# A change to a kernel

A Trainium2 kernel in Tile. Each change is traced through the code before it is run; then its result is given, and at the end why.

## The inputs

From the reference program:

~~~python
D_MODEL = 1024
BATCH = 1
SEQ = 256
DEPTH = 2
PLE_DIM = 256
HEAD_DIM = 128
MIX_WIDTH = D_MODEL
N_HEADS_A = MIX_WIDTH // (2 * HEAD_DIM)
A_QK_DIM = HEAD_DIM // 2
A_V_DIM = HEAD_DIM
N_HEADS_B = MIX_WIDTH // (2 * HEAD_DIM)
N_HEADS_C = MIX_WIDTH // HEAD_DIM
ROPE_THETA = 500000.0
ROPE_FRACTION = 4
QBLK = 128
DILATED_PATTERNS = ((128, 1), (512, 4), (2048, 16))
FORGET_BIAS_INIT = 2.0
RMS_EPS = 1e-6
N_EVEN = (DEPTH + 1) // 2
N_ODD = DEPTH // 2
A_QK_WIDTH = N_HEADS_A * 2 * A_QK_DIM
A_V_WIDTH = N_HEADS_A * A_V_DIM
B_WIDTH = N_HEADS_B * HEAD_DIM
EVEN_IN = 2 * A_QK_WIDTH + A_V_WIDTH + 3 * B_WIDTH + N_HEADS_B + MIX_WIDTH
ODD_IN = 4 * MIX_WIDTH
GRID_W = 64
CTX_LEN = 256
HEAD_DIM_2 = 64
A_HEADS = (D_MODEL // HEAD_DIM_2) // 2
A_KV_HEADS = 2
A_WIDTH = A_HEADS * HEAD_DIM_2
B_HEADS = (D_MODEL // HEAD_DIM_2) // 2
B_WIDTH_2 = B_HEADS * HEAD_DIM_2
DECAY_LORA = 64
ICLR_LORA = 64
GATE_LORA = 128
C_HEADS = D_MODEL // HEAD_DIM_2
C_KV_HEADS = 4
def setup_inputs(seed=0):
    out = dict(first_inputs(seed))
    for name, value in second_inputs(seed + 1).items():
        if name != "x":
            out[name + "_2"] = value
    return out
def setup_inputs(seed=0):
    import zlib
    import numpy as np
    out = dict(_drawn_inputs(seed))
    spreads = {}
    factors = {'norm_g': 4.308,
     'b_forget': 64.0,
     'qn_a': 8.0,
     'kn_a': 8.0,
     'qn_b': 8.0,
     'kn_b': 8.0,
     'lam_q1': 8.0,
     'lam_q2': 2.767,
     'subln_g': 8.0,
     'qn_c': 8.0,
     'kn_c': 8.0,
     'b_mod_2': 11.476,
     'q_gain_2': 64.0,
     'k_gain_2': 64.0,
     'rwkv_w2_2': 5.659,
     'rwkv_a0_2': 3.381,
     'rwkv_a2_2': 2.744,
     'rwkv_k_k_2': 64.0,
     'rwkv_k_a_2': 59.576,
     'rwkv_gn_w_2': 64.0,
     'rwkv_gn_b_2': 64.0,
     'sink_2': 177.449,
     'ctx_2': 5.187,
     'c_ctx_2': 5.608,
     'ffn_in_2': 4.73,
     'ffn_out_2': 4.756,
     'rwkv_r_k_2': 8.0,
     'odd_w_in_2': 8.0,
     'odd_w_out_2': 8.0}
    for name, (base, spread) in spreads.items():
        noise = np.random.default_rng([zlib.crc32(name.encode()), seed]).standard_normal(out[name].shape)
        drawn = base * np.exp(spread * noise) if base else spread * noise
        out[name] = __import__('jax').numpy.asarray(drawn.astype(out[name].dtype))
    for name, factor in factors.items():
        out[name] = (out[name] * factor).astype(out[name].dtype)
    return out
~~~

## The kernel

This version passes the check below. Parts that the changes do not touch are left out, as marked.

~~~python
import functools
import itertools
import math
from contextlib import ExitStack
import numpy as np
import concourse.bass as bass
import concourse.tile as tile
from concourse import mybir
from concourse._compat import with_exitstack
F32 = mybir.dt.float32
F32R = mybir.dt.float32r
AF = mybir.ActivationFunctionType
ALU = mybir.AluOpType
AX = mybir.AxisListType
PSUM = bass.MemoryType.PSUM
NEG = -1.0e30
NS = 4
# ... lines 18 to 25 stand in the diff
WARM = 0
EN = 3
# ... lines 28 to 35 stand in the diff
        0.00027424818836152554, 5.3182982810540125e-05, 1.031338433676865e-05],
    16: [1.0, 0.44036662578582764, 0.193922758102417, 0.08539710938930511, 0.03760603442788124,
         0.016560440883040428, 0.007292666472494602, 0.0032114458736032248, 0.0014142137952148914,
         0.0006227726116776466, 0.00027424818836152554, 0.00012076977145625278, 5.3182982810540125e-05,
         2.3420014258590527e-05, 1.031338433676865e-05, 4.54167093266733e-06],
}
@with_exitstack
def kernel_body(ctx: ExitStack, tc: tile.TileContext, A: dict, out: bass.AP, taps=None):
    nc = tc.nc
    V, S, E = nc.vector, nc.scalar, nc.tensor
    taps = taps or {}
    cpool = ctx.enter_context(tc.tile_pool(name="cpool", bufs=1))
    sm = ctx.enter_context(tc.tile_pool(name="sm", bufs=3))
    uid = [0]
    def nm(s):
        uid[0] += 1
        return f"{s}_{uid[0]}"
    psum, pstack = {}, []
    def open_psum(**conf):
        cm = tc.tile_pool(name=nm("pp"), bufs=1, space=PSUM)
        pool = cm.__enter__()
        pstack.append(cm)
        for tag, n in conf.items():
            psum[tag] = (pool, n)
    def close_psum():
        pstack.pop().__exit__(None, None, None)
    def pst(tag):
        pool, n = psum[tag]
        return pool.tile([128, 512], F32, tag=tag, name=nm(tag), bufs=n)
    MAIN = dict(mm=3, sc=2, tr=1, po=1, wm=1)
    def small(n, tag="s"):
        return sm.tile([128, n], F32, tag=f"{tag}{n}", name=nm("s"))
    def const(name, pool=cpool, tag=None, queue=nc.sync):
        src = A[name]
        t = pool.tile(list(src.shape), F32, tag=tag or name, name=nm(name))
        queue.dma_start(out=t, in_=src)
        return t
    def tap(name, src):
        if name in taps:
            nc.sync.dma_start(out=taps[name], in_=src)
    def r32(ap):
        return ap.bitcast(F32)
    def f32r(ap):
        return ap.bitcast(F32R)
    def split(hi, lo, src):
        S.copy(out=hi, in_=src)
        V.tensor_tensor(out=lo, in0=src, in1=r32(hi), op=ALU.subtract)
# ... lines 83 to 86 left out
    def wload(src, whole=False, raw=None):
# ... lines 88 to 92 left out
        split(hi[:, :n], lo[:, :n], raw[:, :n])
        return (hi, lo, raw) if whole else (hi, lo)
    def mm3(ps, ah, al, bh, bl, first, last):
        E.matmul(out=ps, lhsT=ah, rhs=bh, start=first, stop=False)
        E.matmul(out=ps, lhsT=ah, rhs=bl, start=False, stop=False)
        E.matmul(out=ps, lhsT=al, rhs=bh, start=False, stop=last)
# ... lines 99 to 105 left out
    def stt(o, a, s, b, op0, op1):
        V.scalar_tensor_tensor(out=o, in0=a, scalar=s, in1=b, op0=op0, op1=op1)
    def rsq(o, src, mul, eps, post=None, tag="q"):
# ... lines 109 to 118 left out
        else:
            stt(o, r, post, t, ALU.mult, ALU.mult)
# ... lines 121 to 127 left out
    def open_x():
        nonlocal xres
        xpool[0] = tc.tile_pool(name=nm("xr"), bufs=1, side="right")
# ... lines 131 to 136 left out
    def open_half(i, width=512):
        cm = tc.tile_pool(name=nm("xp"), bufs=1, side="right")
# ... lines 139 to 147 left out
    def close_half(i):
        halves.pop(i).__exit__(None, None, None)
    wpool = [None] * 5
    def open_w():
        wpool[0] = tc.tile_pool(name=nm("wp"), bufs=1, side="right")
# ... lines 153 to 155 left out
    def open_wm(bufs=4):
        wpool[4] = bufs
        wpool[2] = tc.tile_pool(name=nm("wm"), bufs=1, side="right")
# ... lines 159 to 165 left out
    raws = []
    for k in range(0, 8, 2):
        nc.sync.dma_start(out=xres[:, k:k + 2, 0:256], in_=A["xT"][:, k:k + 2])
        if len(raws) < RW:
            raws.append(wraw(A["w_in_even"][4, k // 2]))
# ... lines 171 to 179 left out
        ps = pst(tag)
# ... lines 181 to 197 left out
        ps = pst("sc")
# ... lines 199 to 203 left out
    mods, mpool = {}, [None]
    md = ctx.enter_context(tc.tile_pool(name="md", bufs=1))
    def vectors(l):
        m = cpool.tile([128, 9, 8, 2], F32, tag=f"mod{l}", name=nm("mod"))
        mods[l] = m
        bm = md.tile([128, 72], F32, tag="bm", name=nm("bm"))
        nc.sync.dma_start(out=bm, in_=A["b_mod"][l])
        return m, bm
    def modulation_first():
        m, bm = vectors(0)
        cc = md.tile([128, 8, 2], F32, tag="cc", name=nm("cc"))
        nc.sync.dma_start(out=cc, in_=A["cvec"])
# ... lines 216 to 219 left out
        mods["bm"] = bm
        ps = pst("wm")
        for hf in range(2):
            for c in range(6):
                for g in range(2):
                    raw = wpool[3].tile([128, 4, 256], F32, tag="mraw", name=nm("raw"), bufs=wpool[4])
                    nc.sync.dma_start(out=raw.rearrange("p a b -> p (a b)"), in_=A["w_mod0"][6 * hf + c, g])
# ... lines 227 to 229 left out
                    if hf * c * g < 5:
                        yield
# ... lines 232 to 244 left out
        yield
    def modulation(l, rs):
        if l in mods:
            m, bm = mods[l], mods["bm"]
# ... lines 249 to 252 left out
        raws = []
        def load(n):
            if n < len(work):
                r, q, k = work[n]
                raw = wpool[3].tile([128, 1024], F32, tag="mraw", name=nm("raw"), bufs=wpool[4])
                nc.sync.dma_start(out=raw, in_=A["w_mod"][l, 3 * r + q, k])
                raws.append(raw)
        for n in range(MA):
            load(n)
        for n, (r, q, k) in enumerate(work):
# ... lines 263 to 268 left out
            raw = raws.pop(0)
            for v in range(nv):
# ... lines 271 to 273 left out
                else:
                    stt(acc[:, v], raw, c, acc[:, v], ALU.mult, ALU.add)
            if k == 7:
# ... lines 277 to 281 left out
                if q == 2:
                    yield
                    row = wpool[3].tile([128, 512], F32, tag="row", name=nm("row"), bufs=1)
                    p = slice(0, 64 * nv)
# ... lines 286 to 291 left out
                    for v in range(nv):
                        for hf in range(2):
                            h = slice(4 * hf, 4 * hf + 4)
# ... lines 295 to 298 left out
            yield
    stream = [iter(())]
    fills = [0, 0, 0]
    rate = list(FT)
    def fill(n=1):
        for _ in range(n):
            next(stream[0], None)
    def weave(*gens):
        live = [[iter(g), n] for g, n in gens]
        while live:
            for x in list(live):
                for _ in range(x[1]):
                    if next(x[0], x) is x:
                        live.remove(x)
                        break
    def merge(order, *gens):
        for i in order:
            next(gens[i], None)
            yield
        for g in gens:
            yield from g
    def drain():
        for _ in stream[0]:
            pass
    def rope_tables(pool, half):
# ... lines 324 to 326 left out
        nc.sync.dma_start(out=posi, in_=A["positions"])
# ... lines 328 to 330 left out
        for t in range(2):
# ... lines 332 to 334 left out
            for shift, add in ((0.25, math.pi / 2), (0.0, 0.0)):
# ... lines 336 to 343 left out
                stt(r, n, -c1, ang, ALU.mult, ALU.add)
                stt(r, n, -c2, r, ALU.mult, ALU.add)
                stt(r, n, -c3, r, ALU.mult, ALU.add)
# ... lines 347 to 354 left out
    def gain_tables(pool, gain, cs, half):
        d = gain.shape[-1]
        res = []
        for t in range(2):
            cos, sin = cs[t]
            C = pool.tile([128, d], F32, tag=nm("C"), name=nm("C"))
# ... lines 361 to 364 left out
            stt(Z[:, 0:half], gain[:, half:2 * half], -1.0, sin, ALU.mult, ALU.mult)
# ... lines 366 to 368 left out
    def first_norm(wk, l, hook=None):
        for k in range(8):
            g = ng[:, l, k:k + 1]
            S.activation(out=xh[k][:, 0:256], in_=xres[:, k, 0:256], func=AF.Copy, scale=g)
            stt(xl[k][:, 0:256], xres[:, k, 0:256], g, r32(xh[k][:, 0:256]), ALU.mult, ALU.subtract)
            if hook:
                hook(k)
        return sumsq(wk, slice(0, 256))
    def proj_tok(src, ntok, width=512, kper=2, tok0=0, pre=()):
        pss = [pst("mm" if t < 3 else "sc")[:, :width] for t in range(ntok)]
        for g in range(8 // kper):
# ... lines 380 to 382 left out
            for j in range(kper):
                k = g * kper + j
                for t in range(ntok):
                    sl = slice((tok0 + t) * 128, (tok0 + t + 1) * 128)
                    w = slice(j * width, (j + 1) * width)
                    mm3(pss[t], xh[k][:, sl], xl[k][:, sl], hi[:, w], lo[:, w], k == 0, k == 7)
        return pss
    def projections(w, seq, pre=()):
        for n, c in enumerate(seq):
            pss = proj_tok(w[c], 2, pre=pre)
            pre = [wload(w[seq[n + 1]][g]) for g in range(PRE)] if n + 1 < len(seq) else ()
            yield pss
    def qk_heads(wk, ps, rstd, G, rope, gain, post, dst):
# ... lines 396 to 408 left out
        if rope is not None:
            C, Z = rope
# ... lines 411 to 418 left out
        else:
            for g in range(G):
                stt(yg[:, g], xg[:, g], rs[:, g:g + 1], gain, ALU.mult, ALU.mult)
        transpose4(dst, [y[:, j * 128:(j + 1) * 128] for j in range(4)], lambda o, s: acopy(o, s.rearrange("p (j t) -> p j t", j=4)))
    def out_proj(*a, **k):
        for _ in out_steps(*a, **k):
            pass
    def out_steps(src, kt, mh, ml, evac, ahead=None, k0=0):
        for m in range(8):
# ... lines 428 to 433 left out
            for k in range(kt):
                w = slice(k * 128, (k + 1) * 128)
                mm3(ps[:, :n], hi[:, w], lo[:, w], mh[k], ml[k], k == 0, k == kt - 1)
            evac(m, ps[:, :n])
            yield
    def gate_out(o_sb, zs, hf):
        for q in range(2):
            def cp(_, s, q=q):
                hi, lo = (t[:, :, 256 + q * 128:384 + q * 128] for t in xb[hf])
                split(hi, lo, s.rearrange("p (j t) -> p j t", j=4))
            for hh in (0, 1):
                c = slice(hf * 512 + hh * 256, hf * 512 + hh * 256 + 256)
# ... lines 446 to 461 left out
        ps = pst("tr")
# ... lines 463 to 469 left out
    def even_layer(l):
        with tc.tile_pool(name=nm("ev"), bufs=1) as pk, tc.tile_pool(name=nm("evw"), bufs=2) as wk:
            pre = []
            def hook(k):
                n = k // 2
                if k % 2 and n < len(raws):
                    pre.append(wload(A["w_in_even"][4, n], raw=raws[n]))
# ... lines 477 to 479 left out
            def difference():
# ... lines 481 to 485 left out
                stt(lam[:, 0:1], le[:, 1:2], -1.0, le[:, 0:1], ALU.mult, ALU.add)
                ts(lam[:, 1:2], lam[:, 0:1], -1.0, -lam_init)
            w = A["w_in_even"]
# ... lines 489 to 491 left out
            def qk(c, G, rope, gain, post):
                dst = pk.tile([128, 4, 256], F32, tag=f"qk{c}", name=nm("qk"))
                pss = next(proj)
# ... lines 495 to 497 left out
            def vals(c):
                dst = pk.tile([128, 2, 512], F32, tag=f"v{c}", name=nm("v"))
                pss = next(proj)
# ... lines 501 to 512 left out
            for h in range(4):
                for q in range(2):
                    n = 128 * (q + 1)
                    pz = []
                    for j in range(2):
                        hb = slice(64 * j, 64 * j + 64)
# ... lines 519 to 526 left out
                    stt(pz[0][0][:, :n], pz[0][0][:, :n], r1, pz[1][0][:, :n], ALU.mult, ALU.add)
# ... lines 528 to 532 left out
                    pv(wk, pz[0][0], n, va, slice(h * 128, (h + 1) * 128), oA)
            wfh = pk.tile([128, 32], F32R, tag="wfh", name="wfh")
            wfl = pk.tile([128, 32], F32R, tag="wfl", name="wfl")
            split(wfh, wfl, wf)
            pf = pst("sc")
            for k in range(8):
                f = slice(4 * k, 4 * k + 4)
                mm3(pf[0:4, 0:256], wfh[:, f], wfl[:, f], xh[k][:, 0:256], xl[k][:, 0:256], k == 0, k == 7)
# ... lines 541 to 548 left out
            for t in range(2):
                stt(f[:, t], pft[:, 4 * t:4 * t + 4], rstd[:, t:t + 1], bfor, ALU.mult, ALU.add)
# ... lines 551 to 565 left out
            for hp in range(2):
# ... lines 567 to 570 left out
                for j in range(2):
                    h = 2 * hp + j
                    for q in range(2):
                        stt(biasB[:, q, h], pc[:, j * 256:(j + 1) * 256], cq[:, q, h:h + 1], cmask[:, q], ALU.add, ALU.add)
# ... lines 575 to 578 left out
            for h in range(4):
                for q in range(2):
                    o = o_sb[:, q, h * 128:(h + 1) * 128]
                    i = 2 * h + q
                    stt(o, o, ors[:, i:i + 1], subln, ALU.mult, ALU.mult)
            for h in range(4):
                for q in range(2):
# ... lines 586 to 593 left out
                    pv(wk, p, n, vb, slice(h * 128, (h + 1) * 128), oB)
            for c in range(2):
                pss = next(proj)
# ... lines 597 to 599 left out
            mix_out(A["w_out_even"])
    def odd_layer(l):
        with tc.tile_pool(name=nm("od"), bufs=1) as pk, tc.tile_pool(name=nm("odw"), bufs=2) as wk:
# ... lines 603 to 607 left out
            w = A["w_in_odd"]
# ... lines 609 to 611 left out
            for hf in range(2):
                vt = pk.tile([128, 2, 512], F32, tag=f"v{hf}", name=nm("v"))
                pss = next(proj)
# ... lines 615 to 617 left out
                for c, rope, post in ((hf, tq, 128 ** -0.5), (2 + hf, tk, None)):
                    dst = pk.tile([128, 4, 256], F32, tag=f"qk{c}", name=nm("qk"))
                    pss = next(proj)
# ... lines 621 to 623 left out
                for h in range(4):
                    for q in range(2):
# ... lines 626 to 634 left out
                        pv(wk, p, n, vt, slice(h * 128, (h + 1) * 128), oC)
            for c in range(2):
                pss = next(proj)
# ... lines 638 to 640 left out
            mix_out(A["w_out_odd"])
    def ple(l, en=None):
        with tc.tile_pool(name=nm("pl"), bufs=1) as pk, tc.tile_pool(name=nm("plw"), bufs=2) as wk:
            pT = pk.tile([128, 2, 256], F32, tag="pT", name=nm("pT"))
            nc.sync.dma_start(out=pT, in_=A["pT"][l])
            ph = pk.tile([128, 2, 256], F32R, tag="ph", name=nm("ph"))
            pl_ = pk.tile([128, 2, 256], F32R, tag="pl", name=nm("pl"))
            split(ph, pl_, pT)
            emb = pk.tile([128, 8, 256], F32, tag="emb", name=nm("emb"))
            for g in range(2):
                hi, lo = wload(A["w_ple"][l, g])
                for j in range(4):
                    ps = pst("mm")
                    for k in range(2):
                        w = slice((2 * j + k) * 128, (2 * j + k + 1) * 128)
                        mm3(ps[:, :256], hi[:, w], lo[:, w], ph[:, k], pl_[:, k], k == 0, k == 1)
                    vcopy(emb[:, 4 * g + j], ps[:, :256])
            for k in range(8):
                split(xh[k][:, 0:256], xl[k][:, 0:256], xres[:, k, 0:256])
# ... lines 660 to 663 left out
            def ev(m, ps):
                sg = wk.tile([128, 256], F32, tag="sg", name=nm("sg"))
                S.activation(out=sg, in_=ps, func=AF.Sigmoid)
                tt(sg, sg, emb[:, m], ALU.mult)
                tt(xres[:, m, 0:256], sg, xres[:, m, 0:256], ALU.add)
            out_proj(A["w_ple_gate"][l], 8, [a[:, 0:256] for a in xh], [a[:, 0:256] for a in xl], ev)
# ... lines 670 to 673 left out
    class Entry:
        def __init__(self, l, i, T, tags=("sc", "sc", "sc", "sc"), ahead=True):
            self.cm = tc.tile_pool(name=nm("en"), bufs=1, side="right")
# ... lines 677 to 685 left out
            vcopy(self.bz[:, :, 0:2], mods[l][:, i])
        def tile(self, tag, n, bufs=1):
            return (self.left or self.wk).tile([128, n], F32, tag=tag, name=nm(tag), bufs=bufs)
        def raw(self, k, vs):
            m, i = mods[self.l], self.i
            for v in vs:
                c, s = slice(v * 256, v * 256 + 256), m[:, i + 1, k, v:v + 1]
                S.activation(out=xh[k][:, c], in_=xres[:, k, c], func=AF.Copy, scale=s)
                stt(xl[k][:, c], xres[:, k, c], s, r32(xh[k][:, c]), ALU.mult, ALU.subtract)
            self.square(k, slice(vs[0] * 256, vs[-1] * 256 + 256))
# ... lines 696 to 704 left out
        def last(self, k):
            x = xres[:, k, 0:256]
            self.square(k, slice(0, 256))
# ... lines 708 to 725 left out
        def norm(self, k):
            m, i, T = mods[self.l], self.i, self.T
            x, y = self.tile("nx", 512, 2), self.tile("ny", 512, 2)
            tt(x[:, :T], xres[:, k, :T], (self.ps if k < EN else self.rb)[:, :T], ALU.mult)
            for v in range(T // 256):
                c = slice(v * 256, v * 256 + 256)
                S.activation(out=y[:, c], in_=x[:, c], func=AF.Identity, scale=m[:, i + 1, k, v:v + 1], bias=m[:, i, k, v:v + 1])
            split(xh[k][:, :T], xl[k][:, :T], y[:, :T])
        def norm_half(self, k, v):
            m, i, c = mods[self.l], self.i, slice(v * 256, v * 256 + 256)
            y, b = self.tile("ny", 256, 3), m[:, i, k, v:v + 1]
            stt(y, xres[:, k, c], m[:, i + 1, k, v:v + 1], self.ps[:, 0:256], ALU.mult, ALU.mult)
            S.activation(out=xh[k][:, c], in_=y, func=AF.Identity, bias=b)
            stt(xl[k][:, c], y, b, r32(xh[k][:, c]), ALU.add, ALU.subtract)
        def products(self, ws):
            T = self.T
            pss = [pst("mm")[:, :T] for _ in ws]
            for k in range(8):
                f = slice(k * 128, (k + 1) * 128)
                for ps, (hi, lo, raw) in zip(pss, ws):
                    mm3(ps, hi[:, f], lo[:, f], xh[k][:, :T], xl[k][:, :T], k == 0, k == 7)
                if k == KT:
                    self.total()
                if k == KB:
                    ps = pst(self.tags[1])
                    for n, w in enumerate(ws):
# ... lines 752 to 756 left out
                    acopy(row[:, :128 * len(ws)], ps[:, :128 * len(ws)])
# ... lines 758 to 760 left out
            for n in range(len(ws)):
                E.matmul(out=ps[:, 2 * n:2 * n + 2], lhsT=row[:, n * 128:(n + 1) * 128], rhs=msel[:, 0:2], start=True, stop=True)
            self.add = small(6, "bs")
            vcopy(self.add[:, :2 * len(ws)], ps[:, :2 * len(ws)])
# ... lines 765 to 776 left out
    for k in range(8):
        nc.sync.dma_start(out=xres[:, k, 256:512], in_=A["ctxT"][:, k])
# ... lines 779 to 782 left out
    def resid(l, i, T):
        m = mods[l]
        def ev(k, ps):
            for v in range(T // 256):
                c = slice(v * 256, v * 256 + 256)
                stt(xres[:, k, c], ps[:, c], m[:, i, k, v:v + 1], xres[:, k, c], ALU.mult, ALU.add)
        return ev
    def also(ev, en, n=8):
        def both(k, ps):
# ... lines 792 to 794 left out
            elif not en.ahead:
                en.square(k, slice(0, en.T))
            elif k < n:
                en.raw(k, tuple(range(en.T // 256)))
# ... lines 799 to 801 left out
    def ffn(l, s, T, en, nxt, store=None):
        with tc.tile_pool(name=nm("ff"), bufs=1) as pk, tc.tile_pool(name=nm("ffw"), bufs=2) as wk:
# ... lines 804 to 806 left out
            for part, (f0, nf) in enumerate(FF_PARTS):
                if part == 0:
                    cm = tc.tile_pool(name=nm("ffe"), bufs=1)
                    en.left = cm.__enter__()
                    ws = [wload(A["ffn_in"][l, s, u // 2, u % 2], True) for u in range(2 if T == 512 else 3)]
                    pss = en.products(ws)
                    for k in range(EN):
                        en.norm(k)
                    g, up = en.tile("fg", 512), en.tile("fu", 512)
                    gate1 = wk.tile([128, 512], F32, tag="fg", name=nm("fg")) if len(ws) > 2 else None
                    for ps, x in zip(pss, (g, up, gate1)):
                        tt(x[:, :T], ps, en.rb[:, :T], ALU.mult)
                    for v in range(T // 256):
                        c = slice(v * 256, v * 256 + 256)
                        S.activation(out=g[:, c], in_=g[:, c], func=AF.Silu, bias=en.add[:, v:v + 1])
                        stt(g[:, c], up[:, c], en.add[:, 2 + v:3 + v], g[:, c], ALU.add, ALU.mult)
                        if gate1 is not None:
                            S.activation(out=gate1[:, c], in_=gate1[:, c], func=AF.Silu, bias=en.add[:, 4 + v:5 + v])
                    split(hh[:, 0, :T], hl[:, 0, :T], g[:, :T])
# ... lines 826 to 829 left out
                for j in range(1 - min(part, 1), nf):
                    pss = []
                    first = gate1 if part == 0 and j == 1 else None
                    for u in range(2):
                        if u == 0 and first is not None:
                            continue
                        hi, lo = wload(A["ffn_in"][l, s, f0 + j, u])
                        fill(fills[2])
                        ps = pst("mm")
                        for k in range(8):
                            w = slice(k * 128, (k + 1) * 128)
                            mm3(ps[:, :T], hi[:, w], lo[:, w], xh[k][:, :T], xl[k][:, :T], k == 0, k == 7)
# ... lines 842 to 847 left out
                    split(hh[:, j, :T], hl[:, j, :T], g[:, :T])
                src = A["ffn_out8"][l, s] if part == 0 else A["ffn_out7"][l, s, part - 1]
# ... lines 850 to 877 left out
    def gqa(get, units, store, sink=None, mask=None, tags=("sc", "tr", "po")):
        for q, kv, nk, qS, K, vt in units:
            N = nk * 128
            if True:
# ... lines 882 to 884 left out
                def score(i):
# ... lines 886 to 888 left out
                    c = slice(i, i + 1)
# ... lines 890 to 909 left out
                if sink is None:
                    score(0)
                    for i in range(4):
# ... lines 913 to 915 left out
                        yield
                else:
                    for i in range(4):
                        score(i)
                        yield
# ... lines 921 to 924 left out
                    if q == 1:
                        S.activation(out=se, in_=nmx, func=AF.Exp)
                        stt(den, se, sink[2], den, ALU.mult, ALU.add)
                    V.reciprocal(out=rz, in_=den)
                    for i in range(4):
                        turn(i)
                        yield
# ... lines 932 to 937 left out
                yield
# ... lines 939 to 953 left out
    def even_mixer(l, en):
        T = 512
        close_psum()
        with tc.tile_pool(name=nm("em"), bufs=1) as pk, tc.tile_pool(name=nm("rf"), bufs=2) as fp, \
                tc.tile_pool(name=nm("emd"), bufs=1, space=bass.MemoryType.DRAM) as dp:
# ... lines 959 to 962 left out
            D = dict(q=dram("qd", 4, 8, 128), k=dram("kd", 4, 512), vv=dram("vvd", 4, 128), o=dram("oTd", 8, 512), g=dram("gd", 4, 512), x=en.store, f=dram("fd", 12, 512), lo=dram("lod", 3, 512), v=dram("vd", 4, 512))
            rc = const("rcols", pk)
            C = {n: const(n, pk) for n in ("rwkv_wa", "rtri", "gmask", "tmask", "eye2", "sgn")}
# ... lines 966 to 977 left out
            for n, un in enumerate(order):
                un["dq"], un["dy"], un["u"], un["up"] = dq[n % NS], dy[n % NS], n % 2, n % 4 // 2
# ... lines 980 to 984 left out
            def shift(j, x, f):
                S.activation(out=f, in_=x, func=AF.Copy, scale=c0[:, j:j + 1])
                f2, x2 = f.rearrange("p (s t) -> p s t", s=2), x.rearrange("p (s t) -> p s t", s=2)
                stt(f2[:, :, 1:256], x2[:, :, 0:255], mu[:, 0, j:j + 1], f2[:, :, 1:256], ALU.mult, ALU.add)
                stt(f2[:, :, 0:255], x2[:, :, 1:256], mu[:, 1, j:j + 1], f2[:, :, 0:255], ALU.mult, ALU.add)
# ... lines 990 to 994 left out
            with tc.tile_pool(name=nm("emn"), bufs=1) as wk:
                en.left = wk
                pss = en.products([wload(A["even_r"][12 + j], True) for j in range(2)])
                for k in range(EN):
                    en.norm(k)
                for j in range(2):
                    z, f = en.tile("fu", 512), en.tile("fg", 512, 2)
                    tt(z, pss[j], en.rb, ALU.mult)
                    for v in range(2):
                        c = slice(v * 256, v * 256 + 256)
# ... lines 1005 to 1008 left out
                pre = {14: wload(A["even_r"][14]), 4: wload(A["even_r"][4])} if GA[0][0] == "l" else {}
                prek = [wload(A["even_kv"][g]) for g in range(2)] if GA[0][0] == "k" else ()
                preq = [wload(A["even_q"][0])] if GA[1][0] == "q" else ()
# ... lines 1012 to 1015 left out
            C["up"], C["us"] = [held[0].__enter__(), None], held[1].__enter__()
            with tc.tile_pool(name=nm("ga"), bufs=1) as ga, tc.tile_pool(name=nm("emw"), bufs=2) as wk:
# ... lines 1018 to 1040 left out
                def do_k(_):
                    pss = proj_tok(A["even_kv"], 4, 256, 4, pre=prek)
# ... lines 1043 to 1057 left out
                def do_q(_):
                    pss = proj_tok(A["even_q"], 4, pre=preq)
# ... lines 1060 to 1073 left out
                def shifted(j):
                    hi, lo = pre.pop(j, None) or wload(A["even_r"][j])
                    ps = pst("mm")
                    for k in range(8):
                        w = slice(k * 128, (k + 1) * 128)
                        mm3(ps, hi[:, w], lo[:, w], xh[k], xl[k], k == 0, k == 7)
                    return shift(j, ps, wk.tile([128, 512], F32, tag="rf", name=nm("rf"), bufs=3))
                def do_l(_):
                    low(2, shifted(14))
                def do_r(f):
                    kf = shifted(4 + f)
                    rf = shifted(f)
                    sq = wk.tile([128, 512], F32, tag="qs", name=nm("sq"))
                    S.activation(out=sq, in_=kf, func=AF.Square, scale=rc[:, 0, f:f + 1])
                    rk = wk.tile([128, 512], F32, tag="qy", name=nm("rkr"))
                    stt(rk, rf, rc[:, 2, f:f + 1], kf, ALU.mult, ALU.mult)
                    ps = pst("fr")
                    for i, x in enumerate((sq, rk)):
                        for t in range(4):
                            c = 8 * i + 2 * t
                            E.matmul(out=ps[:, c:c + 2], lhsT=x[:, t * 128:(t + 1) * 128], rhs=hsel, start=True, stop=True)
                    vcopy(bon[:, :, 2 * f:2 * f + 2], ps[:, 8:16].rearrange("p (t a) -> p t a", t=4))
                    rs = small(8, "kkrs")
                    rsq(rs, ps[:, 0:8], 1.0, 1e-6, tag="kk")
                    ps = pst("fr")
                    for t in range(4):
                        rb = wk.tile([128, 2, 64], F32, tag="rb", name=nm("rb"))
                        vcopy(rb, bc(rs[:, 2 * t:2 * t + 2], 64))
                        E.matmul(out=ps[:, t * 128:(t + 1) * 128], lhsT=rb.rearrange("p a b -> p (a b)"), rhs=ident, start=True, stop=True)
                    kk = wk.tile([128, 512], F32, tag="kk", name=nm("kk"), bufs=1)
                    stt(kk, kf, rc[:, 0, f:f + 1], ps, ALU.mult, ALU.mult)
                    for i, x in enumerate((rf, kf, kk)):
                        nc.sync.dma_start(out=D["f"][:, 4 * i + f], in_=x)
                units = [rwkv_in(fp, C, D, un) for un in order]
                def front(u):
                    next(units[u])
                def back(u):
                    order[u].update(next(units[u]))
                def solve(u):
                    rwkv_solve(C, order[u])
                def do_v(f):
                    vf = shifted(8 + f)
                    stage(D["v"][:, :, f * 128:(f + 1) * 128], 4, [vf[:, t * 128:(t + 1) * 128] for t in range(4)])
                do = dict(k=do_k, q=do_q, l=do_l, r=do_r, v=do_v, f=front, b=back, s=solve)
                for what, n in GA:
                    do[what](n)
            close_psum()
            close_w()
            close_half(1)
            close_half(0)
            open_psum(gg=1, m=2, y=1, sc=1, tr=1)
            atto = []
            rwkv(C, D, order, (front, back, solve), bon, yac, attended(l, C, D, fp, atto))
            return mixed(l, D, yac, atto, held)
    def attended(l, C, D, fp, atto):
        up, us = C["up"][0], C["us"]
        def cut(pool, tag, *shape):
# ... lines 1131 to 1152 stand in the diff
            yield
        for m in range(EARLY):
# ... lines 1155 to 1165 stand in the diff
        with tc.tile_pool(name=nm("rk"), bufs=1) as pk:
            eye2 = C["eye2"]
            C["lw"] = []
            for n in range(2):
                C["lw"].append([pk.tile([128, 4, 4, 64], F32, tag=f"lw{n}{ch}", name=nm("lw")) for ch in range(2)])
                for ch in range(2):
                    nc.gpsimd.memset(C["lw"][n][ch], 0.0)
            si = []
            for n in range(2):
                x = pk.tile([128, 2, 2, 4, 64], F32, tag=f"si{n}", name=nm("si"))
                nc.gpsimd.memset(x, 0.0)
                for par in range(2):
                    hb = half(1 - par)
                    for d in range(2):
                        acopy(x[hb, d, par], eye2[hb].unsqueeze(1).to_broadcast([64, 4, 64]))
                si.append(x)
            with tc.tile_pool(name=nm("ru"), bufs=2) as up, tc.tile_pool(name=nm("rw"), bufs=1) as wk, tc.tile_pool(name=nm("at"), bufs=1) as ap:
                stream[0] = merge(ORDER, iter(()), even_attention(D, ap, ("sc", "tr", "tr")))
                C["up"][1], C["wk"] = up, wk
                tm = gate_consts(D, pk)
                side = iter(())
                def steps(p):
                    tiles = ((2, 3), (0, 1))[p // 2]
                    z = {(un["d"], un["t"]): un["z"] for un in order[4 * (p // 2):2 * p + 2]}
                    for n in (0, 1) if p % 2 == 0 else (2, 3):
                        yield from rwkv_step(n, tiles, z, si, yac)
                ahead = 2
                for n in range(8 + ahead):
                    rate[:] = FE.get(n, FT)
                    if n == 8:
                        stream[0] = itertools.chain(stream[0], early)
                    if n < 8:
                        for do, what in zip((back, front, solve), "bfs"):
                            u = n + 2 * (what == "f")
                            if u < 8 and (what, u) not in GA:
                                do(u)
                    if n >= ahead:
                        u = n - ahead
                        for _ in rwkv_maps(C, D, order[u]):
                            fill(rate[3])
                            next(side, None)
                        if u % 2:
                            for _ in steps(u // 2):
                                fill(rate[4])
                            if u == 3:
                                side = itertools.chain(*(g for t in (2, 3) for g in (gates(D, bon, tm, t), readout(D, tm, t, yac[:, t % 2], True))),
                                                       *(gates(D, bon, tm, t) for t in (0, 1)))
                for _ in side:
                    fill(FR)
                drain()
    def mixed(l, D, yac, atto, held):
        close_psum()
        close_psum()
        open_psum(**MAIN)
        open_half(1)
        open_w()
        open_x()
        with tc.tile_pool(name=nm("ro"), bufs=2) as wk:
            def operand(j, c):
                o = wk.tile([128, 512], F32, tag="orel", name=nm("orel"))
                nc.sync.dma_start(out=o[:, c], in_=D["o"][:, j, c])
                split(xh[j][:, c], xl[j][:, c], o[:, c])
            ws = [wraw(A["even_out"][m][:, 0:512]) for m in range(EARLY, 8)]
            side = []
            for t in (0, 1):
                tm = {n: wk.tile([128, 512], F32, tag="ro" + n, name=nm("ro")) for n in ("G", "H", "y2")}
                for i, n in enumerate("GH"):
                    nc.sync.dma_start(out=tm[n], in_=D["g"][:, 2 * t + i])
                side.append(readout(D, tm, t, yac[:, t], False))
            side = itertools.chain(*side)
            for m in range(EARLY, 8):
                nc.sync.dma_start(out=xres[:, m], in_=D["x"][:, m])
            ev = resid(l, 5, 512)
            for m in range(EARLY, 8):
                hi, lo = wload(A["even_out"][m][:, 0:512], raw=ws[m - EARLY])
                ps = pst("mm")
                for k in range(4):
                    w = slice(k * 128, (k + 1) * 128)
                    mm3(ps, hi[:, w], lo[:, w], *atto[k], k == 0, k == 3)
                for _ in range(2):
                    next(side, None)
                ev(m, ps)
                operand(m, slice(256, 512))
            for _ in side:
                pass
            for m in range(EARLY):
                nc.sync.dma_start(out=xres[:, m], in_=D["x"][:, m])
            for t in (0, 1):
                def cp(_, s, t=t):
                    for j in range(4):
                        k, tk = 4 + j, slice(t * 128, (t + 1) * 128)
                        split(xh[k][:, tk], xl[k][:, tk], s[:, j * 128:(j + 1) * 128])
                transpose4(None, [yac[:, t, j * 128:(j + 1) * 128] for j in range(4)], cp)
        for cm in reversed(held):
            cm.__exit__(None, None, None)
        open_half(0)
        open_wm()
        en = Entry(l, 6, 512)
        out_proj(A["even_out"], 4, xh[4:], xl[4:], also(resid(l, 5, 512), en, 4), k0=4)
        for k in range(4, 8):
            en.raw(k, (0, 1))
        return en
    def gate_consts(D, pool):
        tm = {n: pool.tile([128, w], F32, tag="ro" + n, name=nm("ro")) for n, w in (("gn", 1024), ("g2", 512), ("gl", 256), ("y2", 512), ("G", 512), ("H", 512))}
        nc.sync.dma_start(out=tm["gn"], in_=A["gn"].rearrange("p a x -> p (a x)"))
        nc.sync.dma_start(out=tm["g2"], in_=A["rwkv_g2"])
        return tm
    def gates(D, bon, tm, t):
        G, H = tm["G"], tm["H"]
        tok = slice(t % 2 * 128, t % 2 * 128 + 128)
        nc.sync.dma_start(out=tm["gl"][:, tok], in_=D["lo"][:, 2, t * 128:(t + 1) * 128])
        nc.sync.dma_start(out=H, in_=D["v"][:, t])
        hg = H.rearrange("p (h d) -> p h d", h=8)
        tt(hg, hg, bc(bon[:, t], 64), ALU.mult)
        tt(H, H, tm["gn"][:, 512:], ALU.add)
        yield
        ps = pst("fr")
        E.matmul(out=ps, lhsT=tm["gl"][:, tok], rhs=tm["g2"], start=True, stop=True)
        tt(G, tm["gn"][:, :512], ps, ALU.mult)
        tt(H, H, ps, ALU.mult)
        yield
        if t < 2:
            for i, x in enumerate((G, H)):
                nc.sync.dma_start(out=D["g"][:, 2 * t + i], in_=x)
    def readout(D, tm, t, y, turn):
        y2 = tm["y2"]
        yg, y2g = (a.rearrange("p (h d) -> p h d", h=8) for a in (y, y2))
        s1, s2, mean, rs = (small(8, c) for c in ("gm", "gv", "gu", "gr"))
        V.tensor_reduce(out=s1, in_=yg, axis=AX.X, op=ALU.add)
        ts(mean, s1, 1.0 / 64)
        tt(yg, yg, bc(mean, 64), ALU.subtract)
        S.activation(out=y2, in_=y, func=AF.Square)
        yield
        V.tensor_reduce(out=s2, in_=y2g, axis=AX.X, op=ALU.add)
        rsq(rs, s2, 1.0 / 64, 64e-5, tag="gn")
        yield
# ... lines 1302 to 1304 left out
        yield
        if turn:
            transpose4(y2, [y[:, j * 128:(j + 1) * 128] for j in range(4)], acopy)
            nc.sync.dma_start(out=D["o"][:, 4:8, t * 128:(t + 1) * 128], in_=y2.rearrange("p (j x) -> p j x", j=4))
            yield
    def even_attention(D, pool, tags):
# ... lines 1311 to 1317 left out
        def units():
# ... lines 1319 to 1321 left out
            for kv in range(2):
                for q, nk in enumerate((4, 4, 2, 2)):
                    if q == 0:
                        yield from u
# ... lines 1326 to 1331 left out
                    if len(u) > 1:
                        yield u.pop(0)
            yield from u
# ... lines 1335 to 1337 left out
    def half(i):
        return slice(64 * i, 64 * i + 64)
    def rwkv_in(fp, C, D, un):
        d, t, u, dq = (un[n] for n in ("d", "t", "u", "dq"))
        tok = slice(t * 128, (t + 1) * 128)
        db = half(d)
        rtri, gmask = C["rtri"], C["gmask"]
        def w512(tag, shape=(128, 4, 128), pool=fp, bufs=None):
            return pool.tile(list(shape), F32, tag=tag, name=nm(tag), **({"bufs": bufs} if bufs else {}))
# ... lines 1347 to 1349 left out
        ps, pa = pst("fr"), pst("gh")
# ... lines 1351 to 1353 left out
        sg = w512("sg", (128, 512), bufs=1)
        nc.sync.dma_start(out=sg, in_=A["rwkv_w0"][:, d])
        tt(sg, ps, sg, ALU.add)
        S.activation(out=sg, in_=sg, func=AF.Tanh, scale=0.5)
        S.activation(out=sg, in_=sg, func=AF.Copy, bias=1.0)
        eo = w512("eo", (128, 4, 2, 65))
        ei = w512("ei", (128, 4, 2, 64))
        first = 64 * d
        V.memset(eo[:, :, :, first], 1.0)
        ps = pst("fr")
        for f in range(4):
            E.matmul(out=ps[:, f * 128:(f + 1) * 128], lhsT=sg[:, f * 128:(f + 1) * 128], rhs=rtri[:, d], start=True, stop=True)
        pv4 = ps.rearrange("p (f c t) -> p f c t", f=4, c=2)
        S.activation(out=eo[:, :, :, 1 - d:65 - d], in_=pv4, func=AF.Exp)
        S.activation(out=ei, in_=pv4, func=AF.Exp, scale=-1.0)
# ... lines 1369 to 1376 left out
        yield
        up, wk = C["up"][un["up"]], C["us"]
# ... lines 1379 to 1387 left out
        ar = w512("ar", (128, 4, 3, 128), up)
        for f in range(4):
            for ch in range(2):
                S.activation(out=ar[:, f, 0, ch * 64:ch * 64 + 64], in_=C["eye2"], func=AF.Copy, scale=pc[:, f, ch:ch + 1])
        tt(c4(ar[:, :, 2]), c4(kk), exc, ALU.mult)
        tt(c4(ar[:, :, 1]), c4(rT), inc, ALU.mult)
        tt(by_chunk(ak), by_chunk(ak), ei.rearrange("p f c t -> p (f c) t").unsqueeze(2).to_broadcast([128, 8, 2, 64]), ALU.mult)
# ... lines 1395 to 1397 left out
        g = w512("g", (128, 8, 2, 192), up)
        for ch in range(2):
            cc = slice(ch * 64, ch * 64 + 64)
            pq = pst("gg"), pst("gh")
            for f in range(4):
                for q in range(2):
                    hb = half(q)
                    E.matmul(out=pq[q][:, f * 128:(f + 1) * 128], lhsT=ak[hb, f].rearrange("p a t -> p (a t)")[:, ch * 128:ch * 128 + 128],
                             rhs=ar[hb, f, 1:3, cc], start=True, stop=True)
# ... lines 1407 to 1422 left out
        yield dict(ar=ar, g=g)
# ... lines 1424 to 1440 left out
    def rwkv_maps(C, D, un):
        d, t, u, dy, ar, g = (un[n] for n in ("d", "t", "u", "dy", "ar", "g"))
# ... lines 1443 to 1461 left out
        def product(i):
            T = w512("T1", bufs=1)
# ... lines 1464 to 1473 left out
        yield
        T = product(0)
        yield
        update(T)
        V.transpose(flat(x0), flat(x1))
        yield
        T = product(1)
        am = w512("am", (128, 4, 4, 64), bufs=1)
        ps = pst("m")
        for f in range(4):
            E.transpose(ps[:, f * 128:(f + 1) * 128], ar[:, f, 2], ident)
        acopy(am[:, :, 0:4:3], ps.rearrange("p (f a t) -> p f a t", f=4, a=2))
        ps = pst("m")
        each(ps, lambda ch, h: g[half(1 - ch), h, ch, 128:192], lambda ch, h: lw[ch][half(1 - ch), h // 2, 1 + h % 2])
        acopy(am[:, :, 1:3], ps.rearrange("p (f a t) -> p f a t", f=4, a=2))
        yield
        update(T)
        yield
        for i in range(2):
            ps = pst("m")
            for j in range(4):
                h = 4 * i + j
                for ch in range(2):
                    cb = half(ch)
                    E.matmul(out=ps[cb, j * 128:(j + 1) * 128], lhsT=x1[cb, h], rhs=am[cb, h // 2, 2 * (h % 2):2 * (h % 2) + 2],
                             start=True, stop=True)
            for ch in range(2):
                acopy(lw[ch][half(ch), 2 * i:2 * i + 2], ps[half(ch)].rearrange("p (f a t) -> p f a t", f=2, a=4))
        yield
        z = g.rearrange("p (f a) c t -> p c a f t", a=2)[:, :, :, :, 0:128]
        for ch in range(2):
            for par in range(2):
                ps = pst("m")
                pz = ps.rearrange("p (f t) -> p f t", f=4)
                hb, vb = half(par), half(1 - par)
                for f in range(4):
                    h = 2 * f + par
                    E.matmul(out=ps[:, f * 128:(f + 1) * 128], lhsT=lw[ch].rearrange("p f a t -> p f (a t)")[:, f, par * 128:(par + 1) * 128],
                             rhs=g[:, h, ch, 0:128], start=True, stop=True)
                tt(z[hb, ch, par].rearrange("p f (a t) -> p f a t", a=2), pz[hb].rearrange("p f (a t) -> p f a t", a=2),
                   ar[hb, :, 0:2, ch * 64:ch * 64 + 64], ALU.add)
                acopy(z[vb, ch, par], pz[vb])
        un["z"] = z
        yield
    def rwkv_step(n, tiles, z, si, yac):
        s0, s1 = si[n % 2], si[1 - n % 2]
        where = []
        for d in range(2):
            c = n if d == 0 else 3 - n
            where.append((d, tiles[c // 2], c % 2))
        ps = pst("y")
        for d, t, ch in where:
            for f in range(4):
                for par in range(2):
                    E.matmul(out=ps[half(par), d * 256 + f * 64:d * 256 + f * 64 + 64], lhsT=z[d, t][:, ch, par, f, 0:64],
# ... lines 1529 to 1534 stand in the diff
                for d, t, ch in where:
                    h = 2 * f + par
                    E.matmul(out=ps[half(ch), h * 64:(h + 1) * 64], lhsT=z[d, t][:, ch, par, f, 64:128], rhs=s0[:, d, par, f], start=True, stop=True)
        for d, t, ch in where:
            cb = half(ch)
            if n < 2:
                acopy(yac[cb, t % 2], ps[cb])
            else:
                tt(yac[cb, t % 2], yac[cb, t % 2], ps[cb], ALU.add)
        yield
    def odd_mixer(l, en):
        with tc.tile_pool(name=nm("om"), bufs=1) as pk, tc.tile_pool(name=nm("omw"), bufs=2) as wk:
            ropec = const("ropec", pk)
            wmask = const("wmask", pk)
            sk0 = const("sink", pk)
            sink = pk.tile([128, 2, 16], F32, tag="sink2", name="sink2")
            pads = const("pads", pk)
            ts(sink[:, 0], sk0, -1.0)
            ts(sink[:, 1], sk0, -1.0, 0.0, ALU.mult, ALU.min)
            qS = pk.tile([128, 16, 256], F32R, tag="qS", name="qS1")
            def queries(c):
                pss = proj_tok(A["odd_q"][c], 2)
                for t in range(2):
                    x = wk.tile([128, 512], F32, tag="qs", name=nm("qs"))
                    y = wk.tile([128, 512], F32, tag="qy", name=nm("qy"))
                    S.activation(out=x, in_=pss[t], func=AF.Copy, scale=0.125)
                    rope_pairs(wk, x, 8, ropec[:, t, 0], ropec[:, t, 1], y)
                    halves_of(wk, y, 8, False, qS[:, 8 * c:8 * c + 8, t * 128:(t + 1) * 128])
                    yield
            en.left = wk
            for v in (0, 1):
                en.total(2 * v, 2)
                en.spread(False, 2 * v, 2)
                for k in range(8):
                    en.norm_half(k, v)
            en.close()
            for _ in queries(0):
                pass
            K = pk.tile([128, 4, 2, 384], F32R, tag="K", name="K1")
            vt = pk.tile([128, 3, 256], F32, tag="vt", name="vt1")
            pss = proj_tok(A["odd_kv"], 3, tok0=1)
            for t in range(3):
                x = wk.tile([128, 256], F32, tag="ks", name=nm("ks"))
                y = wk.tile([128, 256], F32, tag="ky", name=nm("ky"))
# ... lines 1579 to 1583 left out
            def store(q, kv, s):
                k = 2 * (kv % 2)
                hi, lo = (t[:, k:k + 2, q * 128:(q + 1) * 128] for t in ob)
                split(hi, lo, s)
# ... lines 1588 to 1595 left out
            def proj(c):
                ev = resid(l, 5, 256)
                return out_steps(A["odd_out"], 4, [oc[c][0][:, k] for k in range(4)], [oc[c][1][:, k] for k in range(4)], also(ev, en) if c else ev, k0=4 * c)
# ... lines 1599 to 1602 left out
            for _ in stream[0]:
                pass
            en = Entry(l, 6, 256)
            for _ in proj(1):
# ... lines 1607 to 1614 left out
    tap("m0", mods[0])
# ... lines 1616 to 1632 left out
    with tc.tile_pool(name="fin", bufs=1) as wk:
# ... lines 1634 to 1703 left out
def _layout(x):
# ... lines 1705 to 1738 left out
    o["even_out"] = _feat_chunks(x["even_w_out_2"][0])
# ... lines 1740 to 1754 left out
def _build(arrays, taps=()):
    import concourse.bacc as bacc
    nc = bacc.Bacc("TRN2", target_bir_lowering=False, num_devices=1)
    A = {n: nc.dram_tensor(f"in_{n}", a.shape, mybir.dt.from_np(a.dtype), kind="ExternalInput").ap() for n, a in arrays.items()}
    out = nc.dram_tensor("out_0", (128, 8, 256), F32, kind="ExternalOutput").ap()
    tp = {n: (nc.dram_tensor(f"tap_{n}", s, F32, kind="ExternalOutput").ap() if s else None) for n, s in dict(taps).items()}
    with tile.TileContext(nc) as tc:
        kernel_body(tc, A, out, tp)
# ... lines 1763 to 1770 left out
~~~

## The check

Each version is built for the chip and then run in the instruction-level simulator with its race detector on. The run must end, and the outputs must be finite and agree with the reference within bounds. A version can fail by a data race, a semaphore race, a deadlock, NaN or inf, wrong values, a read of memory that it has not written, or a refusal by the build. The simulator fills memory that was never written with NaN and refuses most reads of bytes that still belong to an earlier tile. Tile gives a tile its slot at its first write; tiles of one tag take their slots in the order in which the code first writes them, while other ready work may be reordered; a deadlock over slots is found when the kernel is built.

## Change 1, to the kernel above

~~~diff
--- before.py
+++ after.py
@@ -18,8 +18,8 @@
 GA = "l0 q0 r0 r1 r2 r3 k0 f0 v0 b0 s0 f1 f2 b1 f3 s1 v1 v2 v3"
 GA = [(c[0], int(c[1])) for c in GA.split()]
 MA = 2
-FT = (2, 1, 2, 0, 2)
-FE = {8: (2, 2, 2, 1, 2), 9: (2, 2, 2, 0, 2)}
+FT = (2, 1, 2, 0, 1)
+FE = {8: (0, 2, 2, 0, 0), 9: (0, 1, 1, 0, 1)}
 FR = 1
 RW = 2
 PRE = 1
@@ -28,8 +28,8 @@
 KT = 0
 KB = 3
 KS = 2
-ORDER = (0, 1) * 60
-EARLY = 4
+ORDER = (0, 1, 0, 1, 0, 1, 0) * 12
+EARLY = 6
 FF_PARTS = ((0, 8), (8, 7), (15, 7))
 INV_FREQ = {
     8: [1.0, 0.193922758102417, 0.03760603442788124, 0.007292666472494602, 0.0014142137952148914,
@@ -1131,22 +1131,19 @@
             t = pool.tile([128, *shape], F32, tag=tag, name=nm(tag))
             t = t.rearrange({2: "p a b -> p (a b)", 3: "p a b c -> p (a b c)"}[len(shape)])
             return [t[:, i * 512:(i + 1) * 512] for i in range(t.shape[-1] // 512)]
+        raws = [x for _ in range(2) for x in cut(up, "ar", 4, 3, 128)]
         ws = [x for _ in range(2) for x in cut(up, "g", 8, 2, 192)]
-        ws = [ws[2 * m:2 * m + 2] for m in range(EARLY)]
-        xs = [x for _ in range(2) for x in cut(up, "ar", 4, 3, 128)] + cut(fp, "ei", 4, 2, 64) + [fp.tile([128, 512], F32, tag="sg", name=nm("sg"), bufs=1)]
+        ws = [tuple(f32r(x) for x in ws[2 * m:2 * m + 2]) for m in range(EARLY)]
         for m in range(EARLY):
-            ws[m].insert(0, xs.pop(0))
-            nc.sync.dma_start(out=ws[m][0], in_=A["even_out"][m][:, 0:512])
-        for m in range(EARLY):
-            nc.sync.dma_start(out=xs[m], in_=D["x"][:, m])
-        for m in range(EARLY):
-            split(f32r(ws[m][1]), f32r(ws[m][2]), ws[m][0])
-            if m % 2:
-                yield
+            nc.sync.dma_start(out=raws[m], in_=A["even_out"][m][:, 0:512])
         places = [x for _ in range(2) for x in cut(fp, "ak", 4, 4, 64)] + cut(us, "fe", 12, 128) + cut(fp, "ei", 4, 2, 64)
+        def weights(m):
+            split(*ws[m], raws[m])
+            nc.sync.dma_start(out=raws[m], in_=D["x"][:, m])
         for j in range(4):
             o = cut(fp, "eo", 4, 2, 65)[0]
             nc.sync.dma_start(out=o, in_=D["o"][:, j])
+            weights(j)
             hl = [f32r(places.pop(0)) for _ in range(2)]
             split(*hl, o)
             atto.append(hl)
@@ -1155,11 +1152,14 @@
             ps = pst(("gg", "gh")[m % 2])
             for k in range(4):
                 w = slice(k * 128, (k + 1) * 128)
-                mm3(ps, f32r(ws[m][1][:, w]), f32r(ws[m][2][:, w]), *atto[k], k == 0, k == 3)
+                mm3(ps, ws[m][0][:, w], ws[m][1][:, w], *atto[k], k == 0, k == 3)
+            if m + 4 < EARLY:
+                weights(m + 4)
+            x = raws[m]
             for v in range(2):
                 c = slice(v * 256, v * 256 + 256)
-                stt(xs[m][:, c], ps[:, c], mods[l][:, 5, m, v:v + 1], xs[m][:, c], ALU.mult, ALU.add)
-            nc.sync.dma_start(out=D["x"][:, m], in_=xs[m])
+                stt(x[:, c], ps[:, c], mods[l][:, 5, m, v:v + 1], x[:, c], ALU.mult, ALU.add)
+            nc.sync.dma_start(out=D["x"][:, m], in_=x)
             yield
     def rwkv(C, D, order, stages, bon, yac, early):
         front, back, solve = stages
@@ -1529,6 +1529,7 @@
                              rhs=s0[:, d, par, f], start=True, stop=True)
         for par, cp in ((0, vcopy), (1, acopy)):
             cp(s1[half(par), :, par].rearrange("p d f v -> p d (f v)"), ps[half(par)].rearrange("p (d x) -> p d x", d=2))
+        yield
         ps = pst("y")
         for f in range(4):
             for par in range(2):
~~~

### Trace

1. The diff, hunk by hunk.
 - `FT`, `FE`: fill rates, which set how many stream steps go between the rwkv steps.
 - `ORDER`: 84 entries instead of 120. `EARLY`: 4 becomes 6.
 - `attended`, set-up: `raws` is cut from two `up` tiles tagged `ar`, and `ws` from two tagged `g`, now as f32r pairs. The `xs` list, the `sg` tile and one `ei` tile go away. A helper `weights(m)` splits `raws[m]` and then loads `D["x"][:, m]` over it.
 - `attended`, product loop: `ws[m][0]` and `ws[m][1]` are the operands, `weights(m + 4)` comes inside the loop, and `x = raws[m]` is the residual buffer.
 - `rwkv_step`: one more `yield` between the state copies and the second `pst("y")`.

2. Does the cutting give enough pieces? An `ar` tile has 4·3·128 = 1536 elements, so 3 pieces, and two tiles give 6 `raws` for m = 0..5. A `g` tile has 8·2·192 = 3072, so 6 pieces, and two give 12 = 2·6. For m = 5, `ws[10:12]` exists. `places` has 4 from `ak`, 3 from `fe` and 1 from `ei`, 8 in all, and four trips pop 2 each. The counts fit exactly.

3. Are those `up` slots free when `early` first writes? `early` joins the stream at n == 8. `un["up"]` is `n % 4 // 2`, so units 4 and 5 were the last to use `C["up"][0]`. Their `ar` and `g` are read in `rwkv_maps` at n = 6 and 7. Their `z`, a view of `g`, is read by `steps(2)` at n = 7. At n = 9 `steps(3)` builds its dictionary from `order[4:8]`. `steps(2)` with n = 0, 1 needs (0, tiles[0]) and (1, tiles[1]), which must be units 4 and 5 since only `order[4:6]` is in its dictionary. `steps(3)` needs the opposite pairs, units 6 and 7, which live in `up[1]`. No later reader of the old tiles is printed, so no slot cycle arises.

4. Run `weights`. j = 0: `split(*ws[0], raws[0])` is a ScalarE copy and a VectorE subtract, both reading `raws[0]`; then the DMA overwrites `raws[0]`. That is a write after read on the same tile, which Tile orders with semaphores. j = 3 uses `raws[3]`, the first piece of the second `ar` tile. In the product loop m = 0 calls `weights(4)` and m = 1 calls `weights(5)`; m = 2..5 call nothing. Thus `ws[4]` and `ws[5]` are written before trips 4 and 5 read them. `raws[m]` holds x before `stt(x[:, c], ps[:, c], ..., x[:, c], ...)` in every trip. The VectorE operation has one PSUM tensor input, `ps`, and SBUF for the rest, which is legal.

5. Does the store and reload of x hold? `D["x"][:, m]` is read by `weights(m)` and stored after `stt` for m = 0..5. In `mixed`, m = 6, 7 load `D["x"]` first and m in `range(EARLY)` = 0..5 load it later. Each of the eight chunks is loaded into `xres` once, from its updated or original value. For the first half of the products, m = 0..5 come from `attended` and m = 6, 7 from the `mm` loop. The residual part is complete.

6. The extra `yield` in `rwkv_step`: both state copies have read the first `y` bank before it, and only `rwkv_step` uses tag `y`. Stream work in between uses other tags in the printed lines. `s1` is not touched by `early`. The rates and `ORDER` alter only the interleaving: `merge` runs `yield from` over what is left, and `drain()` finishes the stream before the pools close. The `side` generator is advanced by `next(side, None)`, which no rate governs, except for the final loop. Nothing breaks here.

7. `EARLY` has other readers, outside the diff. In `mixed`:
 `for m in range(EARLY, 8):` ends with `ev(m, ps)` and `operand(m, slice(256, 512))`.
 `operand(j, c)` loads `D["o"][:, j, c]` and splits it into `xh[j][:, c]` and `xl[j][:, c]`. Here `m` serves two roles: output chunk, and input chunk of the second half of the contraction. With EARLY = 4 the loop covered j = 4, 5, 6, 7. With EARLY = 6 the trips are m = 6 and m = 7 only, so `operand(4, ...)` and `operand(5, ...)` never run.

8. Does anything else fill columns 256:512 of `xh[4]`, `xh[5]`, `xl[4]`, `xl[5]`? The `cp` in `mixed` has `k, tk = 4 + j, slice(t * 128, (t + 1) * 128)` with t in (0, 1), which reaches columns 0:256 only. `readout` with `turn` True stores tokens 256:512 to `D["o"][:, 4:8]`, in DRAM, and `operand` is their only printed reader. The halves were closed in `even_mixer` by `close_half(1)` and `close_half(0)`, and `open_half(1)` in `mixed` makes a new one, so the old contents do not count as written. The body of `open_half` is partly left out; the printed lines show no fill of it.

9. Who reads them? `out_proj(A["even_out"], 4, xh[4:], xl[4:], also(resid(l, 5, 512), en, 4), k0=4)`. In `out_steps` k = 0 and k = 1 are `xh[4]` and `xh[5]`, and `mm3(ps[:, :n], ..., mh[k], ml[k], ...)` reads the moving operand. `resid` with T = 512 uses `ps[:, 256:512]`, so n is 512. The first such matmul, m = 0, k = 0, reads 256 columns per partition that nobody wrote since the half was reopened. That region of SBUF held pools of the rwkv phase in the meantime. The bytes are either another tile's or NaN fill.

10. Other uses of EARLY in `mixed`: `ws` has 2 entries, indexed 0 and 1, which fits. The `side` steps taken in the loop fall to 4, and `for _ in side: pass` takes the rest. These are sound.

11. Weighing. The slot reuse in `attended` and the overwritten `raws` close in steps 3 and 4. The fault of steps 7 to 9 follows from loop bounds alone and occurs on every schedule. NaN or wrong values could only come after the read itself, so the forecast is that the simulator stops at the first product of `out_proj` in `mixed`, on a read of operand columns never written for chunks 4 and 5.

Verdict before the run: it reads memory that it has not written, or goes out of bounds (chance of passing: 4 in 100).

### Result

The version read memory that it had not written, or went out of bounds.

~~~text
RuntimeError: Attempt to read data for sbuf tensor xh_2486_12214 (id: 1842) accessed memory that's potentially conflicting with
  - gp_2308_10975 (line 1313, id: 1758)
  - gp_2426_11663 (line 1313, id: 1821)
~~~

## Trying a fix

Steps 7 to 9 found this. The refused tensor `xh_2486_12214` (id 1842) is likely `xh[4]` or `xh[5]`; its unwritten columns still count as `gp` tiles 1758 and 1821, both from line 1313. A repair must call `operand` for chunks 4 to 7 whatever `EARLY` is.

~~~diff
--- before.py
+++ after.py
@@ -1246,5 +1246,6 @@
                     next(side, None)
                 ev(m, ps)
-                operand(m, slice(256, 512))
+                for j in range(4 + m - EARLY, 8, 8 - EARLY):
+                    operand(j, slice(256, 512))
             for _ in side:
                 pass
~~~

With `EARLY` at 6, trip m = 6 loads chunks 4 and 6 and trip m = 7 loads 5 and 7, so every column that `out_proj` reads is written. The `orel` tag still rotates over two buffers, each use being one load and one split. The `D["o"]` stores precede these loads in program order. What stays open is a wrong value or race after the point of the first stop. Chance of passing: 90 in 100.

The patched version passed the check.

The pass confirms that chunks 4 to 7 are filled before `out_proj` reads them; the patched version was not run on a chip. The patch cures the fault and keeps the whole change, `EARLY = 6` included. It does not fully meet its own aim, "whatever `EARLY` is": at 8 `range(EARLY, 8)` has no trips, so no `operand` call would run. The only chunks to which the patch adds writes are 4 and 5 of `xh` and `xl`, so the pass bears out that the refused read was of those chunks; whether the named tensor is one chunk or holds a whole half rests on the left-out body of `open_half`.

## Why change 1 failed

The rule is the stated checker rule: the simulator refuses most reads of bytes that still belong to an earlier tile, and this matmul's read of its moving operand is one of those. Before the change these lines were protected only because `EARLY` was 4, so the output chunks left to `mixed` were also the four input chunks that `operand` had to fill. By the code a chip would be harmed: the matmul would take stale SBUF bytes as operands and give wrong sums for those tokens (not run).

The trace in hindsight. Step 7 decided it, by spotting the double role of `m` and counting the trips; steps 8 and 9 closed the other writers and found the reader. The numbers hold on recount: 6 `raws`, 12 `ws` pieces, 8 `places`, and 4 `side` steps in the loop. The width n of 512 in step 9 rests on left-out lines of `out_steps`, and step 8 on the unprinted body of `open_half`; the message fits both. It also settles the doubt in step 9 between another tile's data and NaN fill: the bytes still belonged to earlier tiles. The pass of the patched version supports steps 3 to 6 and 10 in the simulator only.

To carry over. When a tuning constant that splits a loop changes, search for every other use of it, and list which indices each statement in those loops no longer covers, above all a load that rides on the same index as the compute.
